# A change to a kernel

A Trainium2 kernel in raw Bass. Each change is traced through the code before it is run; then its result is given, and at the end why.

## The inputs

From the reference program:

~~~python
D_MODEL = 1024
BATCH = 1
SEQ = 512
DEPTH = 1
GRID_W = 64
CTX_LEN = 256
N_HEADS = 8
QK_NOPE_DIM = 64
QK_ROPE_DIM = 32
V_HEAD_DIM = 64
Q_LORA_RANK = 384
KV_LORA_RANK = 256
ROPE_THETA = 10000.0
CONV_DIM = 512
CONV_WIDTH = 3
D_FF = 2816
Q_BLOCK = 128
EPS = 1e-6
ATTN_DIM = N_HEADS * V_HEAD_DIM
KV_END = KV_LORA_RANK
KR_END = KV_END + QK_ROPE_DIM
Q_END = KR_END + Q_LORA_RANK
CX_END = Q_END + CONV_DIM
CB_END = CX_END + CONV_DIM
CC_END = CB_END + CONV_DIM
GA_END = CC_END + D_MODEL
GC_END = GA_END + D_MODEL
IN_COLS = GC_END
kernel_name = 'hybrid_mla_shortconv_convffn_dit_block'
_drawn_inputs = setup_inputs
def setup_inputs(seed: int = 0) -> dict:
    key = jax.random.key(seed)
    ks = jax.random.split(key, 24)
    L, D = DEPTH, D_MODEL
    def nrm(k, shape, fan_in, gain=1.0):
        return jax.random.normal(k, shape, jnp.float32) * (gain * fan_in ** -0.5)
    def norm_gain(k, shape):
        return 1.0 + 0.05 * jax.random.normal(k, shape, jnp.float32)
    def bias(k, shape):
        return 0.02 * jax.random.normal(k, shape, jnp.float32)
    return {
        'x': jax.random.normal(ks[0], (BATCH, SEQ, D), jnp.float32),
        'c': jax.random.normal(ks[1], (BATCH, D), jnp.float32),
        'ctx': jax.random.normal(ks[2], (BATCH, CTX_LEN, D), jnp.float32),
        'c_ctx': jax.random.normal(ks[3], (D,), jnp.float32),
        'w_ada': nrm(ks[4], (L, D, 6 * D), D, 0.5),
        'b_ada': bias(ks[5], (L, 6 * D)),
        'norm1_g': norm_gain(ks[6], (L, D)),
        'w_in': nrm(ks[7], (L, D, IN_COLS), D),
        'q_norm_g': norm_gain(ks[8], (L, Q_LORA_RANK)),
        'kv_norm_g': norm_gain(ks[9], (L, KV_LORA_RANK)),
        'w_uq': nrm(ks[10], (L, Q_LORA_RANK, N_HEADS * (QK_NOPE_DIM + QK_ROPE_DIM)), Q_LORA_RANK),
        'w_ukv': nrm(ks[11], (L, KV_LORA_RANK, N_HEADS * (QK_NOPE_DIM + V_HEAD_DIM)), KV_LORA_RANK),
        'conv_w': nrm(ks[12], (L, CONV_WIDTH, CONV_DIM), CONV_WIDTH),
        'conv_b': bias(ks[13], (L, CONV_DIM)),
        'w_attn_out': nrm(ks[14], (L, ATTN_DIM, D), ATTN_DIM),
        'w_conv_out': nrm(ks[15], (L, CONV_DIM, D), CONV_DIM),
        'w_o': nrm(ks[16], (L, D, D), D),
        'norm2_g': norm_gain(ks[17], (L, D)),
        'w_up': nrm(ks[18], (L, D, 2 * D_FF), D),
        'ffn_conv_w': nrm(ks[19], (L, CONV_WIDTH, 2 * D_FF), CONV_WIDTH),
        'ffn_conv_b': bias(ks[20], (L, 2 * D_FF)),
        'w_down': nrm(ks[21], (L, D_FF, D), D_FF),
        'final_g': norm_gain(ks[22], (D,)),
    }
def setup_inputs(seed=0):
    import zlib
    import numpy as np
    out = dict(_drawn_inputs(seed))
    spreads = {}
    factors = {'ctx': 8.0,
     'c_ctx': 4.159,
     'norm1_g': 3.045,
     'q_norm_g': 8.0,
     'kv_norm_g': 8.0,
     'w_uq': 4.16,
     'conv_b': 26.147,
     'norm2_g': 3.579,
     'ffn_conv_b': 8.0}
    for name, (base, spread) in spreads.items():
        noise = np.random.default_rng([zlib.crc32(name.encode()), seed]).standard_normal(out[name].shape)
        drawn = base * np.exp(spread * noise) if base else spread * noise
        out[name] = __import__('jax').numpy.asarray(drawn.astype(out[name].dtype))
    for name, factor in factors.items():
        out[name] = (out[name] * factor).astype(out[name].dtype)
    return out
~~~

## The kernel

This version passes the check below. Parts that the changes do not touch are left out, as marked.

~~~python
from contextlib import ExitStack
import numpy as np
import concourse.bass as bass
from concourse import mybir
F32 = mybir.dt.float32
F32R = mybir.dt.float32r
ACT = mybir.ActivationFunctionType
ALU = mybir.AluOpType
AX = mybir.AxisListType
P = 128
D = 1024
T = 512
# ... lines 13 to 16 left out
NOPE, ROPE, VDIM = 64, 32, 64
# ... lines 18 to 30 left out
DT = D // P
QT, KVT, CT, FT = QR // P, KVR // P, CONV // P, FF // P
TT, CTT, KT = T // P, C // P, K // P
SCALE = float(QK) ** -0.5
HALVES = ((0, T // 2), (T // 2, T))
SLOTS = 4
UNIT = 1024
# ... lines 38 to 42 left out
R_CW = R_CB + CT
R_END0 = R_CW + 3 * CT
R_FW = P
R_FB = R_FW + 6 * FT
# ... lines 47 to 55 left out
U_MERGE = U_CONV + 3 * CT
U_O = U_MERGE + 3 * DT
U_UP = U_O + DT
# ... lines 59 to 61 left out
def build(nc, x, c, ctx, c_ctx, w_ada, b_ada, norm1_g, w_in, q_norm_g, kv_norm_g, w_uq, w_ukv, conv_w,
# ... lines 63 to 65 left out
    with stack:
        def sem(name):
            return stack.enter_context(nc.semaphore(name))
        def sb(name, shape, dt=F32, scope=stack):
            return scope.enter_context(nc.sbuf_tensor(name, shape, dt))
        raw = sb("raw", [P, SLOTS, UNIT])
        whi = sb("whi", [P, SLOTS, UNIT], F32R)
        wlo = sb("wlo", [P, SLOTS, UNIT], F32R)
        hhi = sb("hhi", [P, DT, T], F32R)
        hlo = sb("hlo", [P, DT, T], F32R)
        work = sb("work", [P, 6, T])
        tab = sb("tab", [P, T])
        ident = sb("ident", [P, P])
        ones = sb("ones", [P, P])
        eps = sb("eps", [P, 1])
        prm = sb("prm", [P, R_END])
        mod = sb("mod", [P, 6 * DT])
# ... lines 83 to 127 left out
        x2T = sb("x2T", [P, DT, T], scope=x2)
# ... lines 129 to 144 left out
        ps = stack.enter_context(nc.psum_tensor("ps", [P, 8, BANK], F32))
# ... lines 146 to 148 left out
        w_hi, w_lo, w_used = sem("w_hi"), sem("w_lo"), sem("w_used")
        S = {}
        def s(name):
            if name not in S:
                S[name] = sem(name)
            return S[name]
        def wait(e, semaphore, value):
            if not (isinstance(value, int) and value <= 0):
                e.wait_ge(semaphore, value)
# ... lines 158 to 201 left out
        def split_hi(act, u, slot):
            arrived(act, u, slot)
            wait(act, w_used, u - SLOTS + 1)
            rv, hv, _ = views(u, slot)
            for n, (r, h) in enumerate(zip(rv, hv)):
                ins = nc.scalar.activation(h, r, ACT.Copy)
            ins.then_inc(w_hi, 1)
        def split_lo(e, u, slot, engine=None):
# ... lines 210 to 214 left out
        def used(e, u):
            e.wait_ge(w_used, u + 1)
# ... lines 217 to 246 left out
        def tile_of(t, slot, k, n=P):
            return t[:, slot, k * n:(k + 1) * n]
        def mm3(pe, o, l, r, start, stop):
            pe.matmul(o, l[0], r[0], start=start, stop=False)
            pe.matmul(o, l[0], r[1], start=False, stop=False)
            return pe.matmul(o, l[1], r[0], start=False, stop=stop)
        def project(pe, o, slot, hi, lo, kt=DT, k0=0, start=True, stop=True):
            for k in range(kt):
                last = mm3(pe, o, (tile_of(whi, slot, k0 + k), tile_of(wlo, slot, k0 + k)),
# ... lines 256 to 362 left out
        def _(pool):
# ... lines 364 to 389 left out
            def keys_split(h):
                pool.wait_ge(s("k_raw"), h // 2 * 2 + 2)
                wait(pool, s("s_ps"), TT * (h - 1))
                src = kraw[h % 2 * NOPE:(h % 2 + 1) * NOPE, :]
# ... lines 394 to 441 left out
        def _(act):
# ... lines 443 to 456 left out
            for u in range(U_ADA, U_Q):
                split_hi(act, u, u % SLOTS)
                if u % 2 == 1 and u // 2 < KT:
# ... lines 460 to 465 left out
                    nc.scalar.activation(small[:, 8 + t:9 + t], small[:, t:t + 1], ACT.Sqrt, bias=eps[:, 0:1],
                                         scale=1.0 / D).then_inc(s("x_rms"), 1)
# ... lines 468 to 475 left out
            for n in range(2 * DT):
                k, (lo, hi, to, g, m) = n % DT, ((0, T, hhi, 0, mod), (T, K, chi, 1, modc))[n // DT]
                nc.scalar.activation(to[:, k, :], xnT[:, k, lo:hi], ACT.Identity, bias=m[:, k:k + 1],
                                     scale=gain[:, g, k:k + 1]).then_inc(s("h_hi"), 1)
# ... lines 480 to 494 left out
            for m in range(KVT):
                used(act, U_KV + m)
                nc.scalar.activation(sqk[m], wide(4 + 2 * m), ACT.Square).then_inc(s("p_sq"), 1)
                nc.scalar.activation(ckraw[:, m, :], wide(4 + 2 * m), ACT.Copy).then_inc(s("p_raw"), 1)
                split_hi(act, U_UQ + 1 + m, (U_UQ + 1 + m) % SLOTS)
            act.wait_ge(s("kstat_ps"), 1)
            nc.scalar.activation(sqk[1], wide(2), ACT.Sqrt, bias=eps[:, 0:1], scale=1.0 / KVR).then_inc(s("k_rms"), 1)
            nc.scalar.activation(small[:, 31:32], eps[:, 0:1], ACT.Exp).then_inc(s("table"), 1)
            split_hi(act, U_UQ + 3, (U_UQ + 3) % SLOTS)
            for h in range(HEADS):
                query_ready(act, h)
                wait(act, s("q_lo"), h - 1)
# ... lines 507 to 510 left out
                if h in (1, 3):
                    split_hi(act, U_V + h // 2, (U_V + h // 2) % SLOTS)
# ... lines 513 to 517 left out
            for kt in range(KT):
# ... lines 519 to 525 left out
                else:
                    used(act, U_V)
                nc.scalar.activation(vs[:, kt, :, 0:VDIM], ps[:, kt % 4, :].rearrange("p (h n) -> p h n", n=VDIM),
                                     ACT.Copy).then_inc(s("v_hi"), 1)
            def exps(g):
                act.wait_ge(s("nbias"), g + 1)
                wait(act, s("t_ps"), g - 2)
                nc.scalar.activation(probs(g), wide(2 * (g % 2)), ACT.Exp, bias=neg_bias(g), scale=q_scale[:, g % TT:g % TT + 1],
                                     accum_out=exp_sum(g)).then_inc(s("p_exp"), 1)
            def output_part(h):
                r = slice((h % 2) * VDIM, (h % 2 + 1) * VDIM)
                act.wait_ge(s("pv_ps"), 2 * h + 2)
                wait(act, s("o_sum"), h)
# ... lines 539 to 545 left out
            for g in range(HEADS * TT):
# ... lines 547 to 551 left out
                wait(act, s("pv_ps"), g // 2 - 1)
# ... lines 553 to 565 left out
                if g in CONV_SPLITS:
                    n = CONV_SPLITS.index(g)
                    split_hi(act, U_CONV + n, n)
            output_part(HEADS - 1)
            output_hi(HEADS - 1)
            for j in range(CT):
                cx, y = work[:, 3 * (j % 2), :], work[:, 3 * (j % 2) + 2, :]
                used(act, U_CONV + 3 * j)
                wait(act, s("z_lo"), j - 1)
# ... lines 575 to 577 left out
                split_hi(act, U_CONV + 3 * j + 4, (3 * j + 4) % SLOTS)
                act.wait_ge(s("c_prod"), j + 1)
                nc.scalar.activation(y, work[:, 3 * (j % 2) + 1, :], ACT.Identity, bias=prm[:, R_CB + j:R_CB + j + 1],
                                     scale=prm[:, R_CW + CT + j:R_CW + CT + j + 1]).then_inc(s("c_mid"), 1)
                split_hi(act, U_CONV + 3 * j + 5, (3 * j + 5) % SLOTS)
                act.wait_ge(s("c_z"), j + 1)
                nc.scalar.activation(zhi[:, j, :], work[:, 3 * (j % 2), :], ACT.Copy).then_inc(s("z_hi"), 1)
                split_hi(act, U_CONV + 3 * j + 6, (3 * j + 6) % SLOTS)
            def merge_hi(i, first):
                for dd in range(4):
                    d = 4 * i + dd
                    b = 4 * (dd % 2)
                    for n in range(3):
                        m = 3 * dd + n
                        if n < 2:
                            used(act, U_MERGE + 3 * d + n)
# ... lines 594 to 599 left out
                            act.wait_ge(s("m_sum"), d + 1)
                            nc.scalar.activation(at1(mhi, d), work[:, 3 * (dd % 2) + 2, :], ACT.Copy).then_inc(s("m_hi"), 1)
                        split_hi(act, U_MERGE + 12 * i + m + 4, m % SLOTS)
            merge_hi(0, True)
            with act.Fori(1, 2) as i:
                merge_hi(i, False)
            split_hi(act, U_O + 4, 0)
            act.wait_ge(s("rows2_ps"), 4)
            nc.scalar.activation(rows2[:, 0:2 * D], ps[0:1, 4:8, :].rearrange("p b n -> p (b n)"), ACT.Copy).then_inc(s("rows2_act"), 1)
            act.wait_ge(s("rows2_ps"), 8)
# ... lines 610 to 634 stand in the diff
                    for n in range(2):
                        used(act, U_UP + 2 * j + n)
                        if first and jj == 0:
                            act.wait_ge(s("h2_lo"), 2 * DT)
                        if not (first and jj < 2):
                            act.wait_ge(s("f_prod"), j - 1)
                        nc.scalar.activation(work[:, 3 * jj + n, :], ps[:, 2 * jj + n, :], ACT.Identity,
                                             bias=col(prm, R_FB + n * FT + j),
                                             scale=col(prm, R_FW + 2 * FT + n * FT + j)).then_inc(s("up_mid"), 1)
                        split_hi(act, U_UP + 4 * i + 2 * jj + n + 4, 2 * jj + n)
# ... lines 645 to 651 left out
            with act.Fori(0, (FT - 4) // 4) as i:
                for n in range(4):
                    split_hi(act, U_DOWN + 4 + 4 * i + n, n)
            for k in range(4 + (FT - 4) // 4 * 4, FT):
                split_hi(act, U_DOWN + k, k % 4)
            nc.scalar.activation(small[:, 31:32], eps[:, 0:1], ACT.Sqrt).then_inc(s("table"), 1)
            for d in range(DT):
                act.wait_ge(s("x3_sum"), d + 1)
                wait(act, s("x3_ssq"), d - 1)
                nc.scalar.activation(work[:, d % 2, :], x2T[:, d, :], ACT.Square).then_inc(s("x3_sq"), 1)
                nc.scalar.activation(yT[:, d, :], x2T[:, d, :], ACT.Copy, scale=prm[:, R_FG + d:R_FG + d + 1]).then_inc(s("y_t"), 1)
            act.wait_ge(s("x3stat_ps"), 1)
            nc.scalar.activation(small[:, 0:TT], ps[:, 7, 0:TT], ACT.Sqrt, bias=eps[:, 0:1], scale=1.0 / D).then_inc(s("x3_rms"), 1)
            for d in (3, 7):
                act.wait_ge(s("x3_rinv"), 1)
                act.wait_ge(s("y_ps"), d + 1)
                for t in range(TT):
                    nc.scalar.activation(yo[:, t, d * P:(d + 1) * P], ps[:, d, t * P:(t + 1) * P], ACT.Copy,
                                         scale=small[:, 4 + t:5 + t]).then_inc(s("y_act"), 1)
        @block.vector
        def _(dve):
# ... lines 673 to 678 left out
            for u in range(U_ADA, U_Q):
                split_lo(dve, u, u % SLOTS, nc.vector)
                if u % 2 == 1 and u // 2 < KT:
# ... lines 682 to 685 left out
                    nc.vector.tensor_scalar(xt[:, t, :], xt[:, t, :], small[:, 24 + t:25 + t], None, ALU.mult).then_inc(s("x_norm"), 1)
# ... lines 687 to 691 left out
            used(dve, U_Q - 1)
            nc.vector.tensor_copy(rows1[:, D:2 * D], ps[0:4, 2:4, :].rearrange("p b n -> p (b n)")).then_inc(s("rows1_dve"), 1)
# ... lines 694 to 696 left out
            for n, m in enumerate((mod[:, 0:2 * DT], modc[:])):
                nc.vector.tensor_tensor(out=m, in0=cols[:, n, :], in1=prm[:, R_BADA:R_BADA + 2 * DT], op=ALU.add).then_inc(s("mods1"), 1)
            dve.wait_ge(s("mods1"), 2)
            for n, m in enumerate((mod[:, 0:2 * DT], modc[:])):
                nc.vector.tensor_tensor(out=m, in0=cols[:, 2 + n, :], in1=m, op=ALU.add).then_inc(s("mods1"), 1)
            dve.wait_ge(s("mods1"), 4)
            for g, m in ((0, mod), (1, modc)):
                nc.vector.scalar_tensor_tensor(out=gain[:, g, :], in0=m[:, DT:2 * DT], scalar=1.0, in1=prm[:, R_N1:R_N1 + DT],
                                               op0=ALU.add, op1=ALU.mult).then_inc(s("mods1"), 2)
            for n in range(2 * DT):
                k, (lo, hi, dst, src) = n % DT, ((0, T, hlo, hhi), (T, K, clo, chi))[n // DT]
                dve.wait_ge(s("h_t"), n + 1)
                dve.wait_ge(s("h_hi"), n + 1)
                nc.vector.tensor_tensor(out=dst[:, k, :], in0=ht[:, n % 2, lo:hi], in1=src[:, k, :].bitcast(F32),
# ... lines 711 to 713 left out
            for m in range(QT):
                dve.wait_ge(s("cq_hi"), m + 1)
                nc.vector.scalar_tensor_tensor(out=cqlo[:, m, :], in0=ps[:, m, :], scalar=prm[:, R_QG + m:R_QG + m + 1],
                                               in1=cqhi[:, m, :].bitcast(F32), op0=ALU.mult, op1=ALU.subtract).then_inc(s("cq_lo"), 1)
                if m >= 1:
                    dve.wait_ge(s("p_sq"), m + 1)
                    wait(dve, s("q_sum"), m - 1)
                    nc.vector.tensor_tensor(out=work[:, 3, :], in0=work[:, 3, :], in1=work[:, 3 + m, :], op=ALU.add).then_inc(s("q_sum"), 1)
# ... lines 722 to 724 left out
            nc.vector.tensor_scalar(q_scale, q_scale, SCALE, None, ALU.mult).then_inc(s("q_rinv"), 1)
            dve.wait_ge(s("p_sq"), QT + 2)
            nc.vector.tensor_tensor(out=sqk[0], in0=sqk[0], in1=sqk[1], op=ALU.add).then_inc(s("k_ssq"), 1)
            dve.wait_ge(s("k_rms"), 1)
            nc.vector.reciprocal(sqk[0], sqk[1]).then_inc(s("k_rinv"), 1)
            used(dve, U_KR)
            dve.wait_ge(s("tab_loaded"), 16)
            kr, tmp = krot[NOPE:QK, :], krot2[NOPE:QK, :]
            nc.vector.tensor_tensor(out=kr[:, 0:T], in0=ps[NOPE:QK, 0, :], in1=tab[NOPE:QK, :], op=ALU.mult).then_inc(s("kr"), 1)
            nc.vector.tensor_tensor(out=tmp, in0=ps[QK:P, 0, :], in1=tab[QK:P, :], op=ALU.mult).then_inc(s("kr"), 1)
            nc.vector.tensor_copy(kr[:, T:K], ps[NOPE:QK, 1, 0:C]).then_inc(s("kr"), 1)
            dve.wait_ge(s("kr"), 3)
            nc.vector.tensor_tensor(out=kr[:, 0:T], in0=kr[:, 0:T], in1=tmp, op=ALU.add).then_inc(s("kr"), 1)
# ... lines 738 to 751 left out
            for h in range(HEADS):
# ... lines 753 to 759 left out
                wait(dve, s("q_lo"), h - 1)
                nc.vector.tensor_tensor(out=qval(h)[NOPE:QK, :], in0=r1, in1=r2, op=ALU.add).then_inc(s("q_rope"), 1)
                if h < KVT:
                    dve.wait_ge(s("k_rinv"), 1)
                    nc.vector.scalar_tensor_tensor(out=ckraw[:, h, :], in0=ckraw[:, h, :], scalar=prm[:, R_KVG + h:R_KVG + h + 1],
                                                   in1=sqk[0], op0=ALU.mult, op1=ALU.mult).then_inc(s("ck_t"), 1)
# ... lines 766 to 774 left out
            def maxima(g):
                dve.wait_ge(s("s_ps"), g + 1)
                wait(dve, s("p_exp"), g - 3)
                nc.vector.reduce_max(neg_max(g), wide(2 * (g % 2)), AX.X, negate=True).then_inc(s("nmax"), 1)
                dve.wait_ge(s("nmax"), g + 1)
                nc.vector.tensor_tensor(out=neg_bias(g), in0=neg_max(g), in1=q_scale[:, g % TT:g % TT + 1], op=ALU.mult).then_inc(s("nbias"), 1)
            def inverse(h):
                dve.wait_ge(s("p_exp"), TT * (h + 1))
                wait(dve, s("diag"), h)
                nc.vector.reciprocal(inv_sum, exp_sum(TT * h, TT)).then_inc(s("rsum"), 1)
            def output_value(h):
                r = slice((h % 2) * VDIM, (h % 2 + 1) * VDIM)
                dve.wait_ge(s("o_part"), h + 1)
                wait(dve, s("o_lo"), h)
                nc.vector.tensor_tensor(out=work[r, 1, :], in0=ps[0:VDIM, 7, :], in1=work[r, 0, :], op=ALU.add).then_inc(s("o_sum"), 1)
                dve.wait_ge(s("o_sum"), h + 1)
                dve.wait_ge(s("r_ps"), h + 1)
                nc.vector.tensor_tensor(out=work[r, 1, :], in0=ps[r, 6, :], in1=work[r, 1, :], op=ALU.mult).then_inc(s("o_val"), 1)
# ... lines 793 to 812 left out
            def ada2_add(n, k, g):
                gg = g * D
# ... lines 815 to 819 left out
                if isinstance(k, int) and k == 0:
                    nc.vector.tensor_scalar(adacc[:, gg:gg + D], ada2[:, g % 2, :], cv, None, ALU.mult).then_inc(s("ada2_used"), 1)
                else:
                    dve.wait_ge(s("ada2_used"), n - 3)
                    nc.vector.scalar_tensor_tensor(out=adacc[:, gg:gg + D], in0=ada2[:, g % 2, :], scalar=cv,
                                                   in1=adacc[:, gg:gg + D], op0=ALU.mult, op1=ALU.add).then_inc(s("ada2_used"), 1)
            for j in range(CT):
                b = 3 * (j % 2)
                cx, prod, y = (work[:, b + n, :] for n in range(3))
                used(dve, U_CONV + 3 * j + 1)
                dve.wait_ge(s("c_x"), j + 1)
                nc.vector.tensor_tensor(out=prod, in0=ps[:, b + 1, :], in1=cx, op=ALU.mult).then_inc(s("c_prod"), 1)
                dve.wait_ge(s("c_mid"), j + 1)
                nc.vector.scalar_tensor_tensor(out=y[:, 1:T], in0=prod[:, 0:T - 1], scalar=prm[:, R_CW + j:R_CW + j + 1],
                                               in1=y[:, 1:T], op0=ALU.mult, op1=ALU.add).then_inc(s("c_tap"), 1)
                dve.wait_ge(s("c_tap"), 2 * j + 1)
                nc.vector.scalar_tensor_tensor(out=y[:, 0:T - 1], in0=prod[:, 1:T], scalar=prm[:, R_CW + 2 * CT + j:R_CW + 2 * CT + j + 1],
                                               in1=y[:, 0:T - 1], op0=ALU.mult, op1=ALU.add).then_inc(s("c_tap"), 1)
                dve.wait_ge(s("c_tap"), 2 * j + 2)
                used(dve, U_CONV + 3 * j + 2)
                nc.vector.tensor_tensor(out=cx, in0=ps[:, b + 2, :], in1=y, op=ALU.mult).then_inc(s("c_z"), 1)
# ... lines 841 to 845 left out
            def merge_lo(i, first):
                for dd in range(4):
# ... lines 848 to 852 left out
                    for n in range(2):
                        used(dve, U_MERGE + 3 * d + 2)
                        dve.wait_ge(s("g_sig"), 2 * d + n + 1)
                        nc.vector.tensor_tensor(out=work[:, w + n, :], in0=ps[:, b + 2 + n, :], in1=work[:, w + n, :],
                                                op=ALU.mult).then_inc(s("m_prod"), 1)
# ... lines 858 to 860 left out
                    nc.vector.tensor_tensor(out=work[:, w + 2, :], in0=work[:, w, :], in1=work[:, w + 1, :],
                                            op=ALU.add).then_inc(s("m_sum"), 1)
                    dve.wait_ge(s("m_hi"), d + 1)
                    nc.vector.tensor_tensor(out=at1(mlo, d), in0=work[:, w + 2, :], in1=at1(mhi, d).bitcast(F32),
                                            op=ALU.subtract).then_inc(s("m_lo"), 1)
            merge_lo(0, True)
            with dve.Fori(1, 2) as i:
                merge_lo(i, False)
            dve.wait_ge(s("rows2_ps"), 8)
            nc.vector.tensor_copy(rows2[:, 2 * D:4 * D], ps[0:1, 4:8, :].rearrange("p b n -> p (b n)")).then_inc(s("rows2_dve"), 1)
            dve.wait_ge(s("cols2_ps"), 1)
            nc.vector.tensor_tensor(out=mod[:, 2 * DT:6 * DT], in0=ps[:, 7, 0:4 * DT], in1=prm[:, R_BADA + 2 * DT:R_BADA + 6 * DT],
                                    op=ALU.add).then_inc(s("mods2"), 4)
# ... lines 874 to 896 stand in the diff
                nc.vector.reciprocal(work[:, 4, lo:hi], work[:, 3, lo:hi]).then_inc(s("x2_rinv"), 1)
            def h2_t(n, k):
                lo, hi = HALVES[n]
                if k == 0:
                    dve.wait_ge(s("x2_rinv"), n + 1)
                wait(dve, s("h2_lo"), n * DT + k - 1)
                nc.vector.scalar_tensor_tensor(out=work[:, k % 2, lo:hi], in0=x2T[:, k, lo:hi], scalar=gain[:, 2, k:k + 1],
                                               in1=work[:, 4, lo:hi], op0=ALU.mult, op1=ALU.mult).then_inc(s("h2_t"), 1)
            def h2_lo(n, k):
                lo, hi = HALVES[n]
                dve.wait_ge(s("h2_hi"), n * DT + k + 1)
                nc.vector.scalar_tensor_tensor(out=hlo[:, k, lo:hi], in0=work[:, k % 2, lo:hi], scalar=mod[:, 3 * DT + k:3 * DT + k + 1],
                                               in1=hhi[:, k, lo:hi].bitcast(F32), op0=ALU.add, op1=ALU.subtract).then_inc(s("h2_lo"), 1)
            inverse_rms2(0)
            h2_t(0, 0)
            for i in range(2 * DT):
# ... lines 913 to 919 stand in the diff
                    j = 2 * i + jj
                    for n in range(2):
                        u, p = work[:, 3 * jj + n, :], ps[:, 2 * jj + n, :]
                        dve.wait_ge(s("up_mid"), 2 * j + n + 1)
                        nc.vector.scalar_tensor_tensor(out=u[:, 1:T], in0=p[:, 0:T - 1], scalar=col(prm, R_FW + n * FT + j),
                                                       in1=u[:, 1:T], op0=ALU.mult, op1=ALU.add).then_inc(s("up_gate" if n == 0 else "up_val"), 1)
                        dve.wait_ge(s("up_gate" if n == 0 else "up_val"), 2 * j + 1)
                        nc.vector.scalar_tensor_tensor(out=u[:, 0:T - 1], in0=p[:, 1:T], scalar=col(prm, R_FW + 4 * FT + n * FT + j),
                                                       in1=u[:, 0:T - 1], op0=ALU.mult, op1=ALU.add).then_inc(s("up_gate" if n == 0 else "up_val"), 1)
# ... lines 929 to 932 left out
                    nc.vector.tensor_tensor(out=work[:, 3 * jj + 2, :], in0=work[:, 3 * jj, :], in1=work[:, 3 * jj + 1, :],
                                            op=ALU.mult).then_inc(s("f_prod"), 1)
# ... lines 935 to 940 left out
            for d in range(DT):
                dve.wait_ge(s("d_ps"), d + 1)
                nc.vector.scalar_tensor_tensor(out=x2T[:, d, :], in0=ps[:, d, :], scalar=mod[:, 5 * DT + d:5 * DT + d + 1],
                                               in1=x2T[:, d, :], op0=ALU.mult, op1=ALU.add).then_inc(s("x3_sum"), 1)
# ... lines 945 to 951 left out
            for d in (0, 1, 2, 4, 5, 6):
                dve.wait_ge(s("y_ps"), d + 1)
                nc.vector.tensor_tensor(out=yo[:, :, d * P:(d + 1) * P], in0=ps[:, d, :].rearrange("p (t n) -> p t n", n=P),
                                        in1=inv, op=ALU.mult).then_inc(s("y_dve"), 1)
        @block.tensor
        def _(pe):
# ... lines 958 to 963 left out
            for u in range(U_ADA, U_Q):
                k, half = (u - U_ADA) // 2, (u - U_ADA) % 2
                unit(u)
                for b in range(2):
                    for w in (whi, wlo):
                        last = pe.matmul(ps[:, 2 * half + b, :], chl[:, k, :], tile_of(w, u % SLOTS, b, 512),
                                         start=k == 0 and w is whi, stop=k == DT - 1 and w is wlo)
                last.then_inc(w_used, 1)
                t = u // 2
                if u % 2 == 1 and t < KT:
                    pe.wait_ge(s("x_norm"), t + 1)
                    wait(pe, s("xT_dve"), t - 1)
                    wait(pe, s("xT_act"), t - 1)
                    for m in range(DT):
                        last = pe.transpose(ps[:, 4 + 2 * (t % 2) + m // 4, (m % 4) * P:(m % 4 + 1) * P],
                                            xt[:, t, m * P:(m + 1) * P], ident[:])
                    last.then_inc(s("xT_ps"), 1)
# ... lines 981 to 988 left out
            for m in range(2 * DT):
                last = pe.transpose(ps[:, 4, 4 * m:4 * m + 4], rows1[:, m * P:(m + 1) * P], ident[0:4, 0:4])
            last.then_inc(s("cols1_ps"), 1)
# ... lines 992 to 996 left out
            for m in range(QT):
                u = U_Q + m
                unit(u)
                for k in range(DT):
                    if m == 0:
                        pe.wait_ge(s("h_lo"), k + 1)
                    last = mm3(pe, ps[:, m, :], (tile_of(whi, u % SLOTS, k), tile_of(wlo, u % SLOTS, k)),
                               (hhi[:, k, :], hlo[:, k, :]), k == 0, k == DT - 1)
                last.then_inc(w_used, 1)
            for n, u in enumerate((U_KV, U_KV + 1, U_KR)):
# ... lines 1007 to 1010 left out
                if n == 1:
                    pe.wait_ge(s("prm_ffn"), 1)
                    pe.wait_ge(s("q_sum"), QT - 1)
                    for t in range(TT):
                        last = pe.matmul(ps[:, 3, t:t + 1], work[:, 3, t * P:(t + 1) * P], ones[:, 0:1], start=True, stop=True)
                    last.then_inc(s("qstat_ps"), 1)
# ... lines 1017 to 1019 left out
                if n == 2:
                    pe.wait_ge(s("k_ssq"), 1)
                    pe.wait_ge(s("q_rms"), 1)
                    pe.matmul(ps[:, 3, 0:C], ones[:], sqk[0][:, T:K], start=True, stop=True)
                    pe.matmul(ps[:, 2, :], ones[:], sqk[0][:, 0:T], start=True, stop=True).then_inc(s("kstat_ps"), 1)
                project(pe, ps[:, bank, :], u % SLOTS, hhi, hlo).then_inc(w_used, 1)
            pe.wait_ge(s("p_raw"), KVT)
            for h in range(HEADS):
                unit(U_UQ + h // 2)
                wait(pe, s("q_rope"), 3 * (h - 3))
                wait(pe, s("q_nope"), h - 3)
                slot = (U_UQ + h // 2) % SLOTS
                for k in range(QT):
                    w = tuple(t[:, slot, (2 * k + h % 2) * P:(2 * k + h % 2 + 1) * P] for t in (whi, wlo))
                    last = mm3(pe, ps[:, 4 + h % 4, :], w, (cqhi[:, k, :], cqlo[:, k, :]), k == 0, k == QT - 1)
                last.then_inc(s("q_ps") if h % 2 == 0 else w_used, 1)
            def keys(pair, part):
# ... lines 1037 to 1040 left out
                for k in range(KVT):
                    w = tuple(t[:, slot, k * 512 + pair * P:k * 512 + (pair + 1) * P] for t in (whi, wlo))
                    last = mm3(pe, ps[:, 6, 0:hi - lo], w, (ckhi[:, k, lo:hi], cklo[:, k, lo:hi]), k == 0, k == KVT - 1)
                last.then_inc(w_used if (pair, part) == (HEADS // 2 - 1, 1) else s("k_ps"), 1)
# ... lines 1045 to 1048 left out
            def values(kt):
                slot = U_V % SLOTS
                wait(pe, s("v_lo"), kt - 3)
                for k in range(KVT):
                    last = mm3(pe, ps[:, kt % 4, :], (ckhi[:, k, kt * P:(kt + 1) * P], cklo[:, k, kt * P:(kt + 1) * P]),
                               (tile_of(whi, slot, k, 512), tile_of(wlo, slot, k, 512)), k == 0, k == KVT - 1)
                last.then_inc(s("v_ps") if kt < KT - 1 else w_used, 1)
# ... lines 1056 to 1065 left out
            def scores(g):
                h, t = g // TT, g % TT
                wait(pe, s("p_exp"), g - 1)
# ... lines 1069 to 1074 left out
                for bank, lo, hi in ((1, T, K), (0, 0, T)):
                    last = mm3(pe, ps[:, 2 * (g % 2) + bank, 0:hi - lo], q,
                               (khi[0:QK, h % 2, lo:hi], klo[0:QK, h % 2, lo:hi]), True, True)
                last.then_inc(s("s_ps"), 1)
            def transposes(g):
                pe.wait_ge(s("p_exp"), g + 1)
                for half, lo, hi in ((0, 0, 4), (1, 4, KT)):
                    wait(pe, s("pt_lo" if half else "pt_lo0"), g)
                    for kt in range(lo, hi):
                        last = pe.transpose(ps[:, 4 + half, (kt - lo) * P:(kt - lo + 1) * P], probs(g)[:, kt * P:(kt + 1) * P], ident[:])
                    last.then_inc(s("t_ps" if half else "t_ps0"), 1)
            def output(h, half, part):
                pe.wait_ge(s("pt_lo"), TT * h + 2 * half + 2)
                wait(pe, s("o_val"), h)
                q = slice(half * 2 * P, (half + 1) * 2 * P)
                for kt in range(3 * part, 3 * part + 3):
                    for n, p_ in enumerate((pthi, ptlo)):
                        last = pe.matmul(ps[:, 7, q], vs[:, kt, h, :], p_[:, kt, q], start=kt == 0 and n == 0,
                                         stop=kt == KT - 1 and n == 1)
                if part == 1:
                    last.then_inc(s("pv_ps"), 1)
            def row_factors(h):
                pe.wait_ge(s("k_raw"), min(2 * (h // 2) + 4, HEADS))
                pe.wait_ge(s("diag"), h + 1)
                pe.matmul(ps[:, 6, :], ones[:], diag, start=True, stop=True).then_inc(s("r_ps"), 1)
# ... lines 1100 to 1125 left out
            for j in range(CT):
                for n in range(3):
                    u = U_CONV + 3 * j + n
                    unit(u)
                    wait(pe, s("c_z"), j - 1)
                    project(pe, ps[:, 3 * (j % 2) + n, :], u % SLOTS, hhi, hlo).then_inc(w_used, 1)
            def merge(i, first):
                for dd in range(4):
# ... lines 1134 to 1138 left out
                    for n in range(2):
                        m = 3 * dd + n
                        pe.wait_ge(w_lo, U_MERGE + 12 * i + m + 1)
                        project(pe, ps[:, b + n, :], m % SLOTS, hhi, hlo).then_inc(w_used, 1)
# ... lines 1143 to 1146 left out
                        pe.wait_ge(s("z_lo"), CT)
                        pe.wait_ge(s("o_lo"), HEADS)
                    for k in range(CT):
                        mm3(pe, ps[:, b + 2, :], (tile_of(whi, slot, k), tile_of(wlo, slot, k)),
                            (qhi[:, 2 * k, :], qlo[:, 2 * k, :]), k == 0, k == CT - 1)
                    project(pe, ps[:, b + 3, :], slot, zhi, zlo, kt=CT, k0=CT).then_inc(w_used, 1)
            merge(0, True)
            with pe.Fori(1, 2) as i:
                merge(i, False)
# ... lines 1156 to 1161 stand in the diff
                    last = pe.transpose(ps[:, 4 + d % 4, t * P:(t + 1) * P], xtok[:, t, d * P:(d + 1) * P], ident[:])
                last.then_inc(s("xT2_ps"), 1)
            for d in range(DT):
                unit(U_O + d)
                wait(pe, s("x2_sum"), d - 3)
                if d == 0:
                    pe.wait_ge(s("m_lo"), DT - 1)
                    pe.wait_ge(s("m_prod"), 2 * DT - 2)
                    project(pe, ps[:, 0, :], 0, mhi, mlo, kt=DT - 1, stop=False)
                    pe.wait_ge(s("m_lo"), DT)
                    mm3(pe, ps[:, 0, :], (tile_of(whi, 0, DT - 1), tile_of(wlo, 0, DT - 1)), (mhi[:, DT - 1, :], mlo[:, DT - 1, :]),
                        False, True).then_inc(w_used, 1)
                    pe.wait_ge(s("ada2_used"), 4 * DT)
                    mod_rows(0)
                elif d == DT - 1:
                    residual_in(d)
# ... lines 1178 to 1183 stand in the diff
                else:
                    if d >= 4:
                        residual_in(d)
                    project(pe, ps[:, d % 4, :], d % SLOTS, mhi, mlo).then_inc(w_used, 1)
                if d == 1:
                    pe.wait_ge(s("rows2_act"), 1)
                    mod_rows(4)
                if d == 3:
                    pe.wait_ge(s("xtok_loaded"), 16 * TT)
                    pe.wait_ge(s("rows2_dve"), 1)
                    for m in range(4 * DT):
                        last = pe.transpose(ps[:, 7, m:m + 1], rows2[:, m * P:(m + 1) * P], ident[0:1, 0:1])
                    last.then_inc(s("cols2_ps"), 1)
                    for n in range(3):
# ... lines 1198 to 1206 stand in the diff
                    for n in range(2):
                        m = 2 * jj + n
                        pe.wait_ge(w_lo, U_UP + 4 * i + m + 1)
                        pe.wait_ge(s("up_gate" if n == 0 else "up_val"), 2 * j - 2)
# ... lines 1211 to 1216 stand in the diff
                            unit(U_UP + m)
                        last = mm3(pe, ps[:, m, lo:hi], (tile_of(whi, m, k), tile_of(wlo, m, k)), (hhi[:, k, lo:hi], hlo[:, k, lo:hi]),
                                   k == 0, k == DT - 1)
                        if (n, k) == (1, DT - 1):
                            last.then_inc(w_used, 1)
            unit(U_UP + 3)
            project(pe, ps[:, 3, :], 3, hhi, hlo).then_inc(w_used, 1)
            with pe.Fori(1, FT // 2) as i:
                up(i)
            def down(k, slot, start=False):
                pe.wait_ge(w_lo, U_DOWN + k + 1)
                pe.wait_ge(s("f_lo"), k + 1)
                for n, m in enumerate((4, 5, 6, 7, 0, 1, 2, 3)):
                    if start and n == 4:
                        pe.wait_ge(s("up_val"), 2 * FT)
                    last = mm3(pe, ps[:, m, :], (tile_of(whi, slot, m), tile_of(wlo, slot, m)),
                               (at1(fhi, k), at1(flo, k)), start, False)
                last.then_inc(w_used, 1)
# ... lines 1235 to 1241 left out
            def result(d):
                pe.wait_ge(s("y_t"), d + 1)
                for t in range(TT):
                    last = pe.transpose(ps[:, d, t * P:(t + 1) * P], yT[:, d, t * P:(t + 1) * P], ident[:])
                last.then_inc(s("y_ps"), 1)
            pe.wait_ge(w_lo, U_ALL)
            pe.wait_ge(s("f_lo"), FT)
            for m in range(DT):
                for k in range(FT - 3, FT):
                    last = mm3(pe, ps[:, m, :], (tile_of(whi, k % SLOTS, m), tile_of(wlo, k % SLOTS, m)),
                               (fhi[:, k, :], flo[:, k, :]), False, k == FT - 1)
                last.then_inc(s("d_ps"), 1)
# ... lines 1254 to 1256 left out
            for t in range(TT):
                last = pe.matmul(ps[:, 7, t:t + 1], work[:, 2, t * P:(t + 1) * P], ones[:, 0:1], start=True, stop=True)
            last.then_inc(s("x3stat_ps"), 1)
# ... lines 1260 to 1264 left out
def rope_table():
# ... lines 1266 to 1269 left out
    for a, at in enumerate((t // GRID_W, t % GRID_W)):
# ... lines 1271 to 1275 left out
def kernel(**inputs):
# ... lines 1277 to 1288 left out
    args.append(nc.dram_tensor("out_dram", (T, D), F32, kind="ExternalOutput").ap())
    build(nc, *args)
    r = run_bass_kernel_spmd(nc, [arrays], core_ids=[0])
    return r.results[0]["out_dram"].reshape(1, T, D)
~~~

## The check

Each version is built for the chip and then run in the instruction-level simulator with its race detector on. The run must end, and the outputs must be finite and agree with the reference within bounds. A version can fail by a data race, a semaphore race, a deadlock, NaN or inf, wrong values, a read of memory that it has not written, or a refusal by the build. The simulator fills memory that was never written with NaN and refuses most reads of bytes that still belong to an earlier tile.

## Change 1, to the kernel above

~~~diff
--- before.py
+++ after.py
@@ -610,25 +610,35 @@
             nc.scalar.activation(small[:, 30:31], eps[:, 0:1], ACT.Sqrt).then_inc(s("table"), 1)
             for d in range(1, SLOTS):
                 split_hi(act, U_O + 4 + d, d)
+            def square2(d, lo, hi):
+                act.wait_ge(s("x2_sum"), d + 1 + (lo > 0))
+                nc.scalar.activation(work[:, d % 2, lo:hi], x2T[:, d, lo:hi], ACT.Square).then_inc(s("x2_sq"), 1)
+            def rms2(n):
+                lo, hi = HALVES[n]
+                act.wait_ge(s("x2stat_ps"), n + 1)
+                nc.scalar.activation(work[:, 3, lo:hi], ps[:, 4 + n, 0:hi - lo], ACT.Sqrt, bias=eps[:, 0:1], scale=1.0 / D).then_inc(s("x2_rms"), 1)
             for d in range(DT):
                 act.wait_ge(s("xT2_ps"), d + 1)
                 nc.scalar.activation(x2T[:, d, :], ps[:, 4 + d % 4, :], ACT.Copy).then_inc(s("x2_in"), 1)
                 wait(act, s("x2_ssq"), d - 1)
-                for n, (lo, hi) in enumerate(HALVES if d == DT - 1 else ((0, T),)):
-                    act.wait_ge(s("x2_sum"), d + n + 1)
-                    nc.scalar.activation(work[:, d % 2, lo:hi], x2T[:, d, lo:hi], ACT.Square).then_inc(s("x2_sq"), 1)
+                if d < DT - 1:
+                    square2(d, 0, T)
                 if SLOTS <= d < DT - 1:
                     split_hi(act, U_O + 4 + d, d % SLOTS)
-            for n, (lo, hi) in enumerate(HALVES):
-                act.wait_ge(s("x2stat_ps"), n + 1)
-                nc.scalar.activation(work[:, 3, lo:hi], ps[:, 4 + n, 0:hi - lo], ACT.Sqrt, bias=eps[:, 0:1], scale=1.0 / D).then_inc(s("x2_rms"), 1)
-            for n, (lo, hi) in enumerate(HALVES):
-                for k in range(DT):
-                    act.wait_ge(s("h2_t"), n * DT + k + 1)
-                    nc.scalar.activation(hhi[:, k, lo:hi], work[:, k % 2, lo:hi], ACT.Identity,
-                                         bias=mod[:, 3 * DT + k:3 * DT + k + 1]).then_inc(s("h2_hi"), 1)
-                    if (n, k) == (0, 0):
-                        split_hi(act, U_UP + 3, 3)
+            square2(DT - 1, *HALVES[0])
+            rms2(0)
+            for i in range(2 * DT):
+                n, k = i // DT, i % DT
+                lo, hi = HALVES[n]
+                act.wait_ge(s("h2_t"), i + 1)
+                nc.scalar.activation(hhi[:, k, lo:hi], work[:, k % 2, lo:hi], ACT.Identity,
+                                     bias=mod[:, 3 * DT + k:3 * DT + k + 1]).then_inc(s("h2_hi"), 1)
+                if i == 1:
+                    square2(DT - 1, *HALVES[1])
+                if i == 4:
+                    rms2(1)
+                if i == 5:
+                    split_hi(act, U_UP + 3, 3)
             def up(i, first):
                 for jj in range(2):
                     j = 2 * i + jj
@@ -874,23 +884,29 @@
             dve.wait_ge(s("mods2"), 4)
             nc.vector.scalar_tensor_tensor(out=gain[:, 2, :], in0=mod[:, 4 * DT:5 * DT], scalar=1.0, in1=prm[:, R_N2:R_N2 + DT],
                                            op0=ALU.add, op1=ALU.mult).then_inc(s("mods2"), 1)
+            def residual(d, lo, hi):
+                dve.wait_ge(s("x2_in"), d + 1)
+                if d == DT - 1 and lo == 0:
+                    dve.wait_ge(s("last_half_ps"), 1)
+                else:
+                    used(dve, U_O + d)
+                src = ps[:, 0, 0:hi - lo] if lo > 0 else ps[:, d % 4, lo:hi]
+                nc.vector.scalar_tensor_tensor(out=x2T[:, d, lo:hi], in0=src, scalar=mod[:, 2 * DT + d:2 * DT + d + 1],
+                                               in1=x2T[:, d, lo:hi], op0=ALU.mult, op1=ALU.add).then_inc(s("x2_sum"), 1)
+            def squares_sum(d, lo, hi):
+                dve.wait_ge(s("x2_sq"), d + 1 + (lo > 0))
+                if d == 0:
+                    nc.vector.tensor_copy(work[:, 2, :], work[:, 0, :]).then_inc(s("x2_ssq"), 1)
+                else:
+                    dve.wait_ge(s("x2_ssq"), d)
+                    nc.vector.tensor_tensor(out=work[:, 2, lo:hi], in0=work[:, 2, lo:hi], in1=work[:, d % 2, lo:hi],
+                                            op=ALU.add).then_inc(s("x2_ssq"), 1)
             for d in range(DT):
-                dve.wait_ge(s("x2_in"), d + 1)
-                for n, (lo, hi) in enumerate(HALVES if d == DT - 1 else ((0, T),)):
-                    if d == DT - 1 and n == 0:
-                        dve.wait_ge(s("last_half_ps"), 1)
-                    else:
-                        used(dve, U_O + d)
-                    src = ps[:, 0, 0:hi - lo] if n == 1 else ps[:, d % 4, lo:hi]
-                    nc.vector.scalar_tensor_tensor(out=x2T[:, d, lo:hi], in0=src, scalar=mod[:, 2 * DT + d:2 * DT + d + 1],
-                                                   in1=x2T[:, d, lo:hi], op0=ALU.mult, op1=ALU.add).then_inc(s("x2_sum"), 1)
-                    dve.wait_ge(s("x2_sq"), d + n + 1)
-                    if d == 0:
-                        nc.vector.tensor_copy(work[:, 2, :], work[:, 0, :]).then_inc(s("x2_ssq"), 1)
-                    else:
-                        dve.wait_ge(s("x2_ssq"), d)
-                        nc.vector.tensor_tensor(out=work[:, 2, lo:hi], in0=work[:, 2, lo:hi], in1=work[:, d % 2, lo:hi],
-                                                op=ALU.add).then_inc(s("x2_ssq"), 1)
+                if d < DT - 1:
+                    residual(d, 0, T)
+                    squares_sum(d, 0, T)
+            residual(DT - 1, *HALVES[0])
+            squares_sum(DT - 1, *HALVES[0])
             def inverse_rms2(n):
                 lo, hi = HALVES[n]
                 dve.wait_ge(s("x2_rms"), n + 1)
@@ -913,7 +929,11 @@
                 if i + 1 < 2 * DT:
                     h2_t((i + 1) // DT, (i + 1) % DT)
                 h2_lo(i // DT, i % DT)
-                if i == 4:
+                if i == 0:
+                    residual(DT - 1, *HALVES[1])
+                if i == 1:
+                    squares_sum(DT - 1, *HALVES[1])
+                if i == 5:
                     inverse_rms2(1)
             def up(i, first):
                 for jj in range(2):
@@ -1156,6 +1176,10 @@
             def mod_rows(b0):
                 for b in range(b0, b0 + 4):
                     pe.matmul(ps[0:1, 4 + b % 4, :], ones[:, 0:1], adacc[:, b * 512:(b + 1) * 512], start=True, stop=True).then_inc(s("rows2_ps"), 1)
+            def norm2_stat(n):
+                lo, hi = HALVES[n]
+                pe.wait_ge(s("x2_ssq"), DT + n)
+                pe.matmul(ps[:, 4 + n, 0:hi - lo], ones[:], work[:, 2, lo:hi], start=True, stop=True).then_inc(s("x2stat_ps"), 1)
             def residual_in(d):
                 wait(pe, s("x2_in"), d - 3)
                 for t in range(TT):
@@ -1178,6 +1202,8 @@
                     for n, (lo, hi) in enumerate(HALVES):
                         wait(pe, s("x2_sum"), d - 3 + n)
                         for k in range(DT):
+                            if (n, k) == (1, DT // 2 + 1):
+                                norm2_stat(0)
                             last = mm3(pe, ps[:, (3, 0)[n], 0:hi - lo], (tile_of(whi, d % SLOTS, k), tile_of(wlo, d % SLOTS, k)),
                                        (mhi[:, k, lo:hi], mlo[:, k, lo:hi]), k == 0, k == DT - 1)
                         last.then_inc(s("last_half_ps") if n == 0 else w_used, 1)
@@ -1198,9 +1224,6 @@
                         residual_in(n)
                     pe.wait_ge(s("mods2"), 4)
                     residual_in(3)
-            for n, (lo, hi) in enumerate(HALVES):
-                pe.wait_ge(s("x2_ssq"), DT + n)
-                pe.matmul(ps[:, 4 + n, 0:hi - lo], ones[:], work[:, 2, lo:hi], start=True, stop=True).then_inc(s("x2stat_ps"), 1)
             def up(i):
                 for jj in range(2):
                     j = 2 * i + jj
@@ -1211,6 +1234,8 @@
                         project(pe, ps[:, m, :], m, hhi, hlo).then_inc(w_used, 1)
             for n, (lo, hi) in enumerate(HALVES):
                 for k in range(DT):
+                    if (n, k) == (0, 2):
+                        norm2_stat(1)
                     pe.wait_ge(s("h2_lo"), n * DT + k + 1)
                     for m in range(3):
                         if k == 0:
~~~

### Trace

1. Hunks in order.
- ACT: `square2` and `rms2` are split out. The second half of the last square moves to `i == 1`, `rms2(1)` to `i == 4`, and `split_hi(act, U_UP + 3, 3)` to `i == 5`. Touched: `work[:, 0]`, `work[:, 1]`, `work[:, 3]`, `x2T`, `hhi`, PSUM banks 4 and 5, `x2_sum`, `x2_sq`, `x2stat_ps`, `x2_rms`, `h2_t`, `h2_hi`.
- DVE: `residual` and `squares_sum` are split out. Only half 0 of d = 7 stays before the normalisation. Touched: banks 0 to 3, `x2T`, `work[:, 2]`, `x2_sum`, `x2_ssq`.
- DVE loop: `residual(7, half 1)` at `i == 0`, `squares_sum(7, half 1)` at `i == 1`, `inverse_rms2(1)` from 4 to 5.
- PE: `norm2_stat` is defined (banks 4 and 5, `x2_ssq`, `x2stat_ps`).
- PE: `norm2_stat(0)` goes inside d = 7 at (n, k) = (1, 5).
- PE: the old loop of two statistics before the up projection is removed.
- PE: `norm2_stat(1)` enters the up loop at (0, 2), before its `h2_lo` wait.

2. Counts. `x2_sum` gets 1 to 7 from d = 0..6, then 8 from half 0 and 9 from half 1. `square2(7, ...)` waits `d + 1 + (lo > 0)`, that is 8 and 9. `x2_sq` likewise reaches 8 and 9, and `squares_sum` waits 8 and 9. `x2_ssq` reaches 8 and 9, and `norm2_stat(n)` waits `DT + n`, 8 and 9. Each semaphore still has a single incrementing engine, so the thresholds agree with the moved work.

3. Does `norm2_stat(0)` inside d = 7 block PE on itself? It needs `x2_ssq` 8, hence `x2_sq` 8, hence `x2_sum` 8. DVE's `residual(7, 0, 256)` waits `last_half_ps` 1, which PE increments after the n = 0 group, before (1, 5). ACT's copy of d = 7 needs only `xT2_ps` 8, issued by `residual_in(d)` at the top of that branch. The chain ends without needing the n = 1 group.

4. Is bank 4 free for that statistic? Its last content is the d = 4 transpose, read by ACT into `x2T[:, 4, :]`. `x2_sq` 8 follows `wait(act, s("x2_ssq"), 6)` and the square of d = 6, whose chain includes `x2_in` 7, so the read is behind. The open accumulation is in bank 0. The skill page PSUM says that `first_mm` clears only the bank it writes, across the quadrants it writes, so the start in bank 4 leaves bank 0's bits alone.

5. The moved square. `square2(7, 256, 512)` writes `work[:, 1, 256:512]`. At this time `h2_t(0, k)` writes `work[:, k % 2, 0:256]` and ACT reads the same low columns, so the two are disjoint. The previous full-width reader of slot 1 is the d = 5 sum, `x2_ssq` 6, awaited by `wait(act, s("x2_ssq"), d - 1)` at d = 7. The first high-half writer of that slot is `h2_t(1, 1)`, issued at i = 8, well after `inverse_rms2(1)` at i = 5, which stands behind `x2_ssq` 9, `x2stat_ps` 2 and `x2_rms` 2.

6. Cross waits in the new interleaving.
- DVE i = 0: `h2_t(0,1)`, `h2_lo(0,0)`, then `residual` half 1, needing `w_used` of `U_O + 7`, which PE gives at the end of d = 7.
- ACT i = 1: `h2_hi` 2, then a wait for `x2_sum` 9, met by the line above.
- DVE i = 1: `h2_t(0,2)`, `h2_lo(0,1)` after `h2_hi` 2, then `x2_sq` 9, met by ACT i = 1.
- PE (0, 2): `x2_ssq` 9, met by DVE i = 1. ACT i = 4 then takes `x2stat_ps` 2, and DVE i = 5 takes `x2_rms` 2.
- `split_hi` of `U_UP + 3` at ACT i = 5 is needed by PE only at `unit(U_UP + 3)` after the halves.
No cycle appears in the printed waits.

7. What did the removed PE block carry? It was `pe.wait_ge(s("x2_ssq"), DT + n)` for n = 0 and 1, before any up matmul. The value 9 meant that DVE had completed both residuals of d = 7, the half-1 read of bank 0 among them. What now stands in front of the first up matmul?

At (n, k) = (0, 0) PE runs `pe.wait_ge(s("h2_lo"), 1)`. For m = 0 it runs `unit(U_UP + 0)` and then `mm3(pe, ps[:, m, lo:hi], ...)` with `k == 0` as start, so it writes `ps[:, 0, 0:256]`.

On DVE, `h2_lo` reaches 1 from `h2_lo(0, 0)` in trip i = 0. After it in program order comes `residual(7, 256, 512)`, with `src = ps[:, 0, 0:hi - lo] if lo > 0`, which is `ps[:, 0, 0:256]`. The bytes are the same ones, in the same bank and all quadrants.

8. Can any other wait order the pair? `used(dve, U_O + 7)` orders the PE d = 7 write before the DVE read, not the read before the next PE write. `h2_lo` 1 is incremented by an instruction ahead of the residual. The next PE wait that covers the residual is `norm2_stat(1)` with `x2_ssq` 9, at k = 2, after m = 0 has been written for k = 0 and k = 1. `h2_lo` 2 at k = 1 is also after the first write.

The body of `unit` is left out. The weights of `U_UP` have their high part split by ACT at d = 4, before this residual, so its known supply gives no later order. No printed line makes PE see `x2_sum` 9 before the write.

9. Consequence. Once `h2_lo` 1 lands, PE begins overwriting bank 0 while DVE is starting its read of the output projection's last half. The PSUM page says that a TensorE write and a VectorE read in one bank × quadrant at once raise `PSUM_COLLISION`, and that hardware does not arbitrate. A late read would also take up-projection partial sums into `x2T[:, 7, 256:512]`, but the unordered access comes before any output comparison. Banks 1 and 2 are not in question: their residuals are d = 5 and 6, complete before `x2_ssq` 8.

10. Remaining places. `norm2_stat(1)` uses bank 5, last read at d = 5, and starts no group in banks 0 to 2. `rms2(1)` writes `work[:, 3, 256:512]`, while `inverse_rms2(0)` reads columns 0:256. `squares_sum(7, half 1)` writes `work[:, 2, 256:512]` while PE reads only `work[:, 2, 0:256]`. Each DVE operation here has at most one PSUM input, so the operands are legal.

11. Weighing. Counts, waits and SBUF columns close. The unclosed place is bank 0: the removed `x2_ssq` 9 wait was one guard of it, and its replacement comes two k-trips late. Forecast: the race detector reports PE's first up matmul against DVE's moved residual read, ahead of any wrong value.

Verdict before the run: it fails with a data race (chance of passing: 4 in 100).

### Result

The version failed with a data race.

~~~text
PsumBankConflict: PSUM bank conflict (core 0): PE WRITE(ps) and the earlier DVE READ(ps) both use PSUM bank 0, partitions 0-31, and nothing orders them: the earlier instruction is DVE instruction #376 and engine PE is only synchronized with DVE instructions through #375.
Prior Instruction I-2988 : DVE TensorScalarPtr wait:S[w_used]>=72 out=[dt.float32@x2T_set+3840:[[4096, 128], [1, 256]]] in=[dt.float32@ps_set:[[4096, 128], [1, 256]], dt.float32@mod_set+23:[[48, 128], [1, 1]], dt.float32@x2T_set+3840:[[4096, 128], [1, 256]]] op0=AluOpType.mult reverse0=False op1=AluOpType.add reverse1=False apply_transpose=False is_tensor_scalar_addr=False is_scalar_tensor_tensor=True is_tensor_tensor_scan=False negate_second_output=False  update:S[x2_sum]++1
Current Instruction I-5920 :  PE Matmult wait:S[w_lo]>=73 out=[dt.float32@ps_set:[[4096, 128], [1, 256]]] in=[dt.float32r@hhi_set:[[4096, 128], [1, 256]], dt.float32r@whi_set:[[4096, 128], [1, 128]]] start_tensor_calc=True stop_tensor_calc=False tile_size=(128, 128) tile_position=(0, 0) 
~~~

## Trying a fix

Steps 7 to 9 found this fault: DVE #376 is the moved `residual` on bank 0, `x2_sum` 9, and #375 is what `h2_lo` 1 covers. PE's `w_lo` 73 matmul needs that `x2_sum` value first; waiting there leaves `norm2_stat(1)` at k = 2.

~~~diff
--- before.py
+++ after.py
@@ -1235,4 +1235,6 @@
             for n, (lo, hi) in enumerate(HALVES):
                 for k in range(DT):
+                    if (n, k) == (0, 0):
+                        pe.wait_ge(s("x2_sum"), DT + 1)
                     if (n, k) == (0, 2):
                         norm2_stat(1)
~~~

`x2_sum` reaches 9 only when the bank 0 read is complete, so the first up matmul is ordered behind it. The new wait needs `w_used` 72, given before it, and ACT's first `h2_hi`, which needs no up matmul, so no cycle arises. Banks 1 to 3 and 5 were traced as free. The remaining risk is a second conflict that the first one hid, perhaps in left-out lines. Chance of passing: 90 in 100.

The patched version passed the check.

The pass bears the forecast out: the added wait closes the race, and no second fault showed in the simulator (not run on a chip). It cures the fault and keeps the moved work, but it also holds the k = 0 matmuls of banks 1 and 2, which did not need it. Calling `residual(DT - 1, *HALVES[1])` before `h2_lo(0, 0)` is another place, untested. "Banks 1 to 3 and 5 were traced as free" overstates: the trace never cleared bank 3.

## Why change 1 failed

The PSUM page of the Trainium skill gives the rule: a TensorE write and a VectorE read of one bank and quadrant need an order. In the passing kernel both residuals preceded the last `x2_ssq` increment, which PE awaited before any up matmul.

A chip would be exposed too: that page reports `PSUM_COLLISION` with wrong read data when the accesses overlap (not run here).

The trace in hindsight. Steps 7 and 8 decided it, and their finding holds: the removed `x2_ssq` wait had guarded bank 0, and with the residual moved behind `h2_lo(0, 0)` no other wait orders its read before the first up matmul.

Step 8 is wrong that the next PE wait to cover the residual is `x2_ssq` 9 at k = 2, and step 11 is wrong that the replacement comes two k-trips late. On DVE `h2_lo(0, 1)` follows the residual, so PE's wait for `h2_lo` 2 at k = 1 already covers it. In bank 0 only the k = 0 matmuls were unordered.

Step 8 left the body of `unit` open; the failing run settles that doubt, since the matmul still had no order. Step 6's finding of no cycle rested on printed waits; the patched version's pass supports it in the simulator.

To carry over. When a PSUM read is moved later past a semaphore increment that the next writer of that bank waits for, check that some wait before that write still covers the read. A wait removed with a relocated statistic may have been the bank's only guard.
